# A change to a kernel

A Trainium2 kernel in raw Bass. Each change is traced through the code before it is run; then its result is given, and at the end why.

## The inputs

From the reference program:

~~~python
D_MODEL = 1024
BATCH = 1
SEQ = 128
DEPTH = 2
DEC_BATCH = 1
DEC_SEQ = 256
PAST_LEN = 128
GRID_W = 64
MLA_HEADS = 8
QK_NOPE_DIM = 64
QK_ROPE_DIM = 32
QK_HEAD_DIM = QK_NOPE_DIM + QK_ROPE_DIM
V_HEAD_DIM = 64
KV_LORA_RANK = 256
MLA_WIDTH = MLA_HEADS * V_HEAD_DIM
RET_HEADS = 4
RET_DK = 128
RET_DV = 128
RET_CHUNK = 128
RET_WIDTH = RET_HEADS * RET_DV
MIX_WIDTH = MLA_WIDTH + RET_WIDTH
IN_SIZES = (MLA_HEADS * QK_HEAD_DIM, KV_LORA_RANK, QK_ROPE_DIM,
            RET_HEADS * RET_DK, RET_HEADS * RET_DK, RET_HEADS * RET_DV, RET_WIDTH)
IN_COLS = sum(IN_SIZES)
D_FF = 2816
N_EXPERTS = 8
TOP_K = 2
EXPERT_FF = 1408
N_DENSE = (DEPTH + 1) // 2
N_MOE = DEPTH // 2
Q_BLOCK = 128
ROPE_BASE = 10000.0
EPS = 1e-6
kernel_name = "hybrid_mla_retention_diffusion_step"
~~~

The reference program's inputs, by name, type and shape:

~~~text
x_prompt: float32 [1, 128, 1024]
x_sample: float32 [1, 256, 1024]
cache_ckv: float32 [1, 2, 128, 256]
cache_krope: float32 [1, 2, 128, 32]
state_ret: float32 [1, 2, 2, 4, 128, 128]
c: float32 [1, 1024]
c_ctx: float32 [1024]
attn_norm: float32 [2, 1024]
ffn_norm: float32 [2, 1024]
w_ada: float32 [2, 1024, 6144]
b_ada: float32 [2, 6144]
w_in: float32 [2, 1024, 3104]
kv_norm: float32 [2, 256]
w_ukv: float32 [2, 256, 1024]
q_norm: float32 [2, 96]
k_norm: float32 [2, 96]
decay_logit: float32 [2, 2, 4]
w_out: float32 [2, 1024, 1024]
w_ffn_gate: float32 [1, 1024, 2816]
w_ffn_up: float32 [1, 1024, 2816]
w_ffn_down: float32 [1, 2816, 1024]
w_router: float32 [1, 1024, 8]
w_exp_gate: float32 [1, 8, 1024, 1408]
w_exp_up: float32 [1, 8, 1024, 1408]
w_exp_down: float32 [1, 8, 1408, 1024]
~~~

## The kernel

This version passes the check below. Parts that the changes do not touch are left out, as marked.

~~~python
import concourse.bass as bass
from concourse import mybir
from contextlib import ExitStack
P = 128
D = 1024
DK = D // P
NT = 3
TOK = NT * P
KIND = (0, 1, 1)
DEPTH = 2
HEADS, NOPE, ROPE = 8, 64, 32
HD = NOPE + ROPE
VD = 64
LORA = 256
RH, RD = 4, 128
Q, CKV, KRP, QR, KR, VR, GG = 0, 768, 1024, 1056, 1568, 2080, 2592
IN_COLS = 3104
# ... lines 18 to 21 left out
RING = 3
# ... lines 23 to 29 stand in the diff
EREM = EFF - EG * BLK
# ... lines 31 to 48 left out
N_CONST = _at
def hybrid_step(nc, x_prompt, x_sample, cache_ckv, cache_krope, state_ret, c, c_ctx, attn_norm, ffn_norm,
                w_ada, b_ada, w_in, kv_norm, w_ukv, q_norm, k_norm, decay_logit, w_out, w_ffn_gate,
                w_ffn_up, w_ffn_down, w_router, w_exp_gate, w_exp_up, w_exp_down, const_tab,
                y_prompt, y_sample, new_ckv, new_krope, new_state):
# ... lines 54 to 60 stand in the diff
        nonlocal n_split
# ... lines 62 to 65 left out
        chunks.append(dict(n=len(chunks), m=m, a=sum(q["m"] is None for q in chunks), src=src, size=size,
                           shape=shape, free=free))
# ... lines 68 to 71 left out
    def sem(name):
        return sems.enter_context(nc.semaphore(name))
    with sems:
        raw_full = [sem(f"raw_full{i}") for i in range(MRING)]
# ... lines 76 to 82 stand in the diff
        for k in range(DK):
            add_ada(0, 0, k)
        for l in range(DEPTH):
            a = 0
            for p in range(NB):
                c0 = IN_ORDER[p] * BLK
# ... lines 89 to 99 left out
            if l == 0:
# ... lines 101 to 106 left out
                chunks[-2]["free"] = (down_done, DENSE)
                chunks[-1]["free"] = (down_done, DENSE + 1)
# ... lines 109 to 115 stand in the diff
        ss_made, rstd_made, htok_made, hT_psum, hT_hi_made, hT_made = (sem(n) for n in (
            "ss_made", "rstd_made", "htok_made", "hT_psum", "hT_hi_made", "hT_made"))
        proj_made = sem("proj_made")
        wrow_loaded, ckv_ss, ckv_rstd, ckv_made, cache_stored = (sem(n) for n in (
# ... lines 120 to 128 left out
        q_sq, qk_ss, qk_rstd, qk_made, qk_rope, hT2_psum, headT_lo = (sem(n) for n in (
            "q_sq", "qk_ss", "qk_rstd", "qk_made", "qk_rope", "hT2_psum", "headT_lo"))
# ... lines 131 to 133 left out
        mT_psum, mT_hi, mT_made, x1_made = sem("mT_psum"), sem("mT_hi"), sem("mT_made"), sem("x1_made")
        gate_silu, act_made, acth_made, actl_made, x2_made = (sem(n) for n in (
            "gate_silu", "act_made", "acth_made", "actl_made", "x2_made"))
# ... lines 137 to 139 left out
        hth_made, htl_made = sem("hth_made"), sem("htl_made")
# ... lines 141 to 149 left out
        def sb(name, shape, dt=f32, where=None):
            return (where or mem).enter_context(nc.sbuf_tensor(name, shape, dt))
        with mem:
# ... lines 153 to 156 left out
            const = sb("const", [P, N_CONST])
            modsb = sb("modsb", [P, 2, 2, D])
            modg = sb("modg", [P, 2, D])
            nw = sb("nw", [P, D])
# ... lines 161 to 167 stand in the diff
            lg = sb("lg", [P, DEPTH, 8])
            lgt = sb("lgt", [P, 2, DEPTH * 8])
            dec = sb("dec", [P, 2, 8])
            wrow = sb("wrow", [P, LORA + 2 * HD])
# ... lines 172 to 189 left out
            mix = {}
            for l in range(DEPTH):
                with ExitStack() as ph:
                    proj = sb(f"proj{l}", [P, NT, IN_COLS], f32, ph)
                    m = {"proj": proj, "sqk": nw[:].rearrange("p (b h e) -> p b h e", b=2, h=HEADS)}
# ... lines 195 to 203 stand in the diff
                        m["kd"] = sb(f"kd{l}", [P, 4, RH, P], f32, a)
# ... lines 205 to 222 left out
            ffn = {}
# ... lines 224 to 230 stand in the diff
                ffn["actl"] = sb("factl", [P, 2, 2, TOK], f32r, ph)
                ffn["tmp"] = sb("ftmp", [P, 2, 512], f32, ph)
            moe = {}
            with ExitStack() as ph:
                moe["hth"] = sb("hth", [P, NT, D], f32r, ph)
                moe["htl"] = sb("htl", [P, NT, D], f32r, ph)
                moe["cmb"] = sb("cmb", [P, NT, 8], f32, ph)
                moe["posc"] = sb("posc", [P, NT, 8 * (1 + CHUNKS_OVER)], f32, ph)
                moe["over"] = sb("over", [1, 8 * CHUNKS_OVER], f32, ph)
# ... lines 240 to 248 stand in the diff
                    moe["r"] = sb("route", [P, 12, NT, 8], f32, a)
# ... lines 250 to 275 left out
                return 2 if k == KD - 1 else 1
# ... lines 277 to 287 stand in the diff
                eng.wait_ge(raw_full[k % MRING], 16 * before + 16 * sum(e_loads(q) for q in ring) * r)
# ... lines 289 to 303 left out
            def expert_free(r, k):
                if k < KD - 1:
                    return (eu_done, EG * r + k // 2 + 1) if k % 2 else (eg_done, EJ * r + k // 2 + 1)
# ... lines 307 to 312 stand in the diff
            SCATTER_AT = ((0,), (1,), (2,), (3,), (4, 5), ())
            def act_gather(act, s, r):
                for b in range(2):
                    act.wait_ge(gath_psum, 2 * r + b + 1)
                    s.activation(moe["xtok"][:, 512 * b:512 * (b + 1)], psum[2 * b][:], ACT.Copy).then_inc(xtok_made, 1)
# ... lines 318 to 656 left out
            def _(sp):
                def load(q, dst):
                    n = q["n"]
                    if n >= RING:
                        before = chunks[n - RING]
                        if before["m"] is None:
                            sp.wait_ge(ada_used, before["a"] + 1)
                        else:
                            sp.wait_ge(lo_made, before["m"] + 1)
                    sp.dma_start(dst, q["src"]).then_inc(raw_full[n % RING], 16)
# ... lines 667 to 673 stand in the diff
                    sp.wait_ge(lo_made, m0 - RING + 1 + 3 * it)
# ... lines 675 to 715 left out
            def _(pool):
                g = nc.gpsimd
                chain = [0]
                def link(ins):
                    chain[0] += 1
                    ins.then_inc(pool_chain, 1)
                    pool.wait_ge(pool_chain, chain[0])
                phase = [0]
                def barrier():
                    phase[0] += 1
# ... lines 726 to 771 stand in the diff
                    w = src.shape[-1]
                    g.tensor_tensor(dst, src, half[:, 0:w], ALU.pow).then_inc(out, 1)
                def norm_rstd(n):
                    for t in range(NT):
                        rstd(pstat[:, t:t + 1], stat[:, t:t + 1], 1.0 / D, ss_made, NT * n + t + 1, rstd_made)
                def rope(view, cosn, sinn, t, nh, dim, tmp, done):
                    w = dim // 4
                    cs = cst(cosn)[:, (t - 1) * dim:t * dim].unsqueeze(1).to_broadcast([P, nh, dim])
                    sn = cst(sinn)[:, (t - 1) * dim:t * dim].rearrange("p (g s w) -> p g s w", g=2, s=2)
                    t1 = tmp[:, 0, 0:nh * dim].rearrange("p (h d) -> p h d", h=nh)
                    t2 = tmp[:, 1, 0:nh * dim].rearrange("p (h g s w) -> p h g s w", h=nh, g=2, s=2)
                    v5 = view.rearrange("p h (g s w) -> p h g s w", g=2, s=2)
                    g.tensor_tensor(t1, view, cs, ALU.mult)
                    for gg in range(2):
                        for s in range(2):
                            last = g.tensor_tensor(t2[:, :, gg, s, :], v5[:, :, gg, 1 - s, :],
# ... lines 788 to 802 stand in the diff
                    if l:
                        pool.wait_ge(qk_rope, 2 * l)
# ... lines 805 to 811 stand in the diff
                        rstd(pstat[:, 8 + t:9 + t], stat[:, 8 + t:9 + t], 1.0 / LORA, ckv_ss, NT * l + t + 1, ckv_rstd)
                    pool.wait_ge(ckv_made, NT * l + 1)
                    g.dma_start(new_ckv[0, l], proj[:, 0, CKV:CKV + LORA]).then_inc(cache_stored, 16)
                    pool.wait_ge(proj_made, NB * NT * l + NT * 2)
# ... lines 816 to 819 left out
                    for kt in range(4):
                        src = kpe[:] if kt == 1 else proj[:, (0, 1, 1, 2)[kt], KRP:KRP + ROPE]
                        last = g.tensor_tensor(ktail[:, kt, :], src, wrow[:, LORA + HD + NOPE:], ALU.mult)
                    link(last)
                    for kt in (2, 3):
# ... lines 825 to 837 stand in the diff
                    for t in (1, 2):
                        pool.wait_ge(qk_made, 7 * l + t + 1)
# ... lines 840 to 845 stand in the diff
                        rstd(pstat[:, 16 + 4 * t:20 + 4 * t], stat[:, 16 + 4 * t:20 + 4 * t], 1.0 / RD, ro_ss,
                             NT * l + t + 1, ro_rstd)
                    barrier()
                    for d in range(2):
                        g.dma_start(new_state[0, l, d].rearrange("h d e -> d h e"), m["st"][:, d]).then_inc(state_stored, 16)
                    for kt in range(4):
                        o = 56 + 8 * kt
                        pool.wait_ge(qk_ss, 7 * l + 3 + kt + 1)
# ... lines 854 to 868 stand in the diff
                    dst = y_prompt[0] if t == 0 else y_sample[0, P * (t - 1):P * t, :]
                    g.dma_start(dst, x[:, t, :]).then_inc(y_stored, 16)
                pool.wait_ge(y_stored, 16 * NT)
                pool.wait_ge(cache_stored, 32 * DEPTH)
                pool.wait_ge(state_stored, 32 * DEPTH)
            @block.scalar
            def _(act):
# ... lines 876 to 878 left out
                def barrier():
                    phase[0] += 1
                    s.drain().then_inc(act_phase, 1)
                    for q in (pe_phase, pool_phase, dve_phase):
                        act.wait_ge(q, phase[0])
                def split_to(m):
                    while nxt[0] <= m and nxt[0] < len(splits):
                        q = splits[nxt[0]]
                        raw_wait(act, q["n"])
                        if pre_free(q["m"]):
                            act.wait_ge(*pre_free(q["m"]))
# ... lines 890 to 928 stand in the diff
                    norm(2 * l, m)
                    for p in range(NB):
                        split_to(min(IN[l, p]["m"] + 2, UKV[l]["m"]))
                        c0 = IN_ORDER[p] * BLK
# ... lines 933 to 936 left out
                        if p == 1:
                            act.wait_ge(proj_made, NB * NT * l + NT * 2)
                            for t in range(NT):
                                if t:
                                    act.wait_ge(ckv_ss, NT * l + t)
                                s.activation(m["sq"][:, 0:LORA], proj[:, t, CKV:CKV + LORA], ACT.Square,
                                             accum_out=stat[:, 8 + t:9 + t]).then_inc(ckv_ss, 1)
                        if p == 2:
                            act.wait_ge(dec_arg, l + 1)
# ... lines 946 to 965 stand in the diff
                        act.wait_ge(rT_psum, 2 * NT * l + 2 * t + 1)
                        s.activation(m["qrT"][:, t], psum[2 * t][:].rearrange("p (h i) -> p h i", h=RH), ACT.Copy).then_inc(rT_made, 1)
                    for t in range(NT):
                        s.activation(proj[:, t, GG:GG + 512], proj[:, t, GG:GG + 512], ACT.Silu).then_inc(silu_g, 1)
# ... lines 970 to 1003 left out
                    barrier()
                    for t in range(NT):
                        act.wait_ge(mT_psum, NT * l + t + 1)
                        for b in range(2):
# ... lines 1008 to 1013 stand in the diff
                    barrier()
                    norm(2 * l + 1, (ffn, moe)[l])
                    if l == 0:
                        def dense_split(off, it):
                            n0, m0 = DN + off, DM + off
                            raw_wait(act, n0, it)
                            act.wait_ge(*dense_free(off, it))
                            s.activation(whi[:, m0 % RING, :], raw[:, n0 % RING, :], ACT.Copy).then_inc(hi_made, 1)
                        def dense_evac(i, par):
                            for ft in range(2):
                                act.wait_ge(gate_done, 2 * i + ft + 1)
                                s.activation(ffn["sg"][:, ft, :], psum[6][:, 0:TOK], ACT.Silu).then_inc(gate_silu, 1)
                                act.wait_ge(act_made, 2 * i + ft + 1)
                                s.activation(ffn["acth"][:, par, ft, :], ffn["act"][:, ft, :], ACT.Copy).then_inc(acth_made, 1)
                        dense_evac(0, 0)
# ... lines 1029 to 1041 stand in the diff
                        s.activation(moe["wrh"][:], moe["wr"][:], ACT.Copy).then_inc(wr_hi, 1)
                        act.wait_ge(route_made, 1)
                        s.activation(moe["r"][:, 1, :, 0:1], moe["r"][:, 1, :, 0:1], ACT.Exp).then_inc(lg_exp, 1)
                        barrier()
# ... lines 1046 to 1053 left out
            def _(dve):
# ... lines 1055 to 1058 left out
                def link(ins):
                    chain[0] += 1
                    ins.then_inc(dve_chain, 1)
                    dve.wait_ge(dve_chain, chain[0])
                def barrier():
                    phase[0] += 1
                    v.drain().then_inc(dve_phase, 1)
                    for q in (pe_phase, pool_phase, act_phase):
                        dve.wait_ge(q, phase[0])
                def split_to(m):
                    while nxt[0] <= m and nxt[0] < len(splits):
                        q = splits[nxt[0]]
                        dve.wait_ge(hi_made, q["m"] + 1)
                        z = q["size"]
# ... lines 1073 to 1121 stand in the diff
                    def rows(name):
# ... lines 1123 to 1131 left out
                    for p in range(NB):
# ... lines 1133 to 1143 left out
                        if p == 4:
                            dve.wait_ge(dec_exp, 3 * (l + 1))
                            for d in range(2):
                                last = v.tensor_tensor(mtmp[:, d], mtmp[:, d],
                                                       cst("tri")[:, P * d:P * (d + 1)].unsqueeze(1).to_broadcast([P, RH, P]), ALU.mult)
# ... lines 1149 to 1168 stand in the diff
                        kr = proj[:, t, KR:KR + RH * RD].rearrange("p (h e) -> p h e", h=RH)
                        v.tensor_tensor(m["kd"][:, i], kr, dec[:, 0, RH * d:RH * (d + 1)].unsqueeze(2).to_broadcast([P, RH, RD]),
                                        ALU.mult).then_inc(kd_made, 1)
# ... lines 1172 to 1274 left out
                    for j in range(4):
                        split_to(OUT[l, j]["m"] + 2 if l == 0 else min(OUT[l, j]["m"] + 2, MM - 1))
                        for t in range(NT):
                            dve.wait_ge(out_psum, 12 * l + 3 * j + t + 1)
                            cs = slice(BLK * j, BLK * (j + 1))
                            n = 3 * j + t
                            if n >= 2:
# ... lines 1282 to 1288 stand in the diff
                    norm(2 * l + 1, (ffn, moe)[l])
                    if l == 0:
                        def dense_split(off, it):
                            n0, m0 = DN + off, DM + off
                            dve.wait_ge(hi_made, m0 + 1 + 3 * it)
                            v.tensor_tensor(wlo[:, m0 % RING, :], raw[:, n0 % RING, :], whi[:, m0 % RING, :].bitcast(f32),
                                            ALU.subtract).then_inc(lo_made, 1)
                        def dense_evac(i, par):
                            for ft in range(2):
# ... lines 1298 to 1301 left out
                                v.tensor_tensor(ffn["actl"][:, par, ft, :], ffn["act"][:, ft, :],
                                                ffn["acth"][:, par, ft, :].bitcast(f32), ALU.subtract).then_inc(actl_made, 1)
                        dense_evac(0, 0)
# ... lines 1305 to 1316 stand in the diff
                            if t:
                                dve.wait_ge(x2_made, t)
                            for hf in range(2):
                                dve.wait_ge(down_done, DENSE + 1)
                                cs = slice(512 * hf, 512 * (hf + 1))
# ... lines 1322 to 1327 stand in the diff
            @block.tensor
            def _(pe):
                mm = nc.tensor.matmul
                phase = [0]
                ada = [0]
                def barrier():
                    phase[0] += 1
                    nc.tensor.drain().then_inc(pe_phase, 1)
                    for q in (act_phase, pool_phase, dve_phase):
                        pe.wait_ge(q, phase[0])
# ... lines 1338 to 1353 left out
                def norm(n, m):
                    for t in range(NT):
# ... lines 1356 to 1367 stand in the diff
                    norm(2 * l, m)
# ... lines 1369 to 1586 left out
~~~

## The check

Each version is built for the chip and then run in the instruction-level simulator with its race detector on. The run must end, and the outputs must be finite and agree with the reference within bounds. A version can fail by a data race, a semaphore race, a deadlock, NaN or inf, wrong values, a read of memory that it has not written, or a refusal by the build. The simulator fills memory that was never written with NaN and refuses most reads of bytes that still belong to an earlier tile. The race detector takes semaphore waits and drains, with what follows from them, as order. Queue order serves between TensorE's matmuls and transposes, except in the row-tile case below; on another engine it does not order a compute instruction's write after an earlier compute instruction's read, whatever the distance. It also counts as data races, when nothing orders them, two engines on one PSUM bank and 32-partition quadrant, reads included; two matmuls from different row tiles of one tiling mode into one bank and quadrant; and two Pool instructions in which different Q7 cores both read or both write the same 16 partitions, the cores being counted from each operand's start partition. A wait on an engine's compute instruction covers its earlier compute instructions. Most reads of SBUF or PSUM bytes last written under another tensor's name are refused, padding included.

## Change 1, to the kernel above

~~~diff
--- before.py
+++ after.py
@@ -23,7 +23,7 @@
 BLK = 256
 ADA_COLS = 2048
 ADA_UNITS = 6 * D // ADA_COLS
-IN_ORDER = [3, 4, 5, 6, 7, 8, 0, 1, 2, 9, 10, 11, 12]
+IN_ORDER = [3, 4, 0, 1, 2, 5, 6, 7, 8, 9, 10, 11, 12]
 NB = len(IN_ORDER)
 DENSE = FF // BLK
 EG = EFF // BLK
@@ -54,7 +54,7 @@
     f32, f32r = mybir.dt.float32, mybir.dt.float32r
     i32, u32 = mybir.dt.int32, mybir.dt.uint32
     ACT, ALU, AX = mybir.ActivationFunctionType, mybir.AluOpType, mybir.AxisListType
-    mod_rows = nc.dram_tensor("mod_rows", (DEPTH * ADA_UNITS, 2, ADA_COLS), f32, kind="Internal").ap()
+    mod_rows = nc.dram_tensor("mod_rows", (DEPTH * ADA_UNITS, P, 512), f32, kind="Internal").ap()
     chunks = []
     n_split = 0
     def add(kind, src, size, shape, free=None):
@@ -76,7 +76,8 @@
         ada_used, hi_made, lo_made = sem("ada_used"), sem("hi_made"), sem("lo_made")
         proj_psum, ukv_psum, out_psum = sem("proj_psum"), sem("ukv_psum"), sem("out_psum")
         gate_done, up_done, down_done = sem("gate_done"), sem("up_done"), sem("down_done")
-        ada_extra = [2 if p % 3 == 0 else 1 for p in range(12)] + [0]
+        ada_extra = [0, 1, 2, 1, 1, 2, 1, 2, 1, 1, 2, 2, 0]
+        assert sum(ada_extra) == 2 * DK and len(ada_extra) == NB
         IN, UKV, OUT = {}, {}, {}
         def add_ada(l, u, k):
             add("plain", w_ada[l, P * k:P * (k + 1), ADA_COLS * u:ADA_COLS * (u + 1)], ADA_COLS, None)
@@ -109,7 +110,9 @@
         MN, MM = len(chunks), n_split
         assert MN % RING == 0 and MM % RING == 0
         splits = [q for q in chunks if q["m"] is not None]
-        setup_dma, setup_dve, setup_act = sem("setup_dma"), sem("setup_dve"), sem("setup_act")
+        c_loaded, ident_loaded, const_loaded = sem("c_loaded"), sem("ident_loaded"), sem("const_loaded")
+        c_silu, cT_psum, cT_made, sigmoid_made = sem("c_silu"), sem("cT_psum"), sem("cT_made"), sem("sigmoid_made")
+        spread_psum, shift_made = sem("spread_psum"), sem("shift_made")
         x_loaded, decay_loaded = sem("x_loaded"), sem("decay_loaded")
         bias_loaded, modrow_made, mod_stored, mod_loaded = sem("bias_loaded"), sem("modrow_made"), sem("mod_stored"), sem("mod_loaded")
         gate_loaded, scale_made = sem("gate_loaded"), sem("scale_made")
@@ -161,7 +164,7 @@
             brow = sb("brow", [P, 512])
             modrow = sb("modrow", [P, 512])
             cT = sb("cT", [P, DK, 32])
-            craw = sb("craw", [P, 2, DK])
+            craw = modg[0:2 * DK, 0, 0:P]
             stat = sb("stat", [P, 64])
             pstat = sb("pstat", [P, 128])
             half = sb("half", [P, 8])
@@ -195,9 +198,9 @@
                     with ExitStack() as a:
                         m["hTh"] = sb(f"hTh{l}", [P, DK, TOK], f32r, a)
                         m["hTl"] = sb(f"hTl{l}", [P, DK, TOK], f32r, a)
-                        m["htok"] = sb(f"htok{l}", [P, 2, D], f32, a)
-                        m["rt"] = sb(f"ropetmp{l}", [P, 2, 512], f32, a)
-                        m["sq"] = sb(f"sqtmp{l}", [P, HEADS * HD], f32, a)
+                        m["htok"] = sb(f"htok{l}", [P, NT, D], f32, a)
+                        m["rt"] = m["htok"][:, 1, :].rearrange("p (b n) -> p b n", b=2)
+                        m["sq"] = m["htok"][:, 2, 0:HEADS * HD]
                     with ExitStack() as a:
                         m["qrT"] = sb(f"qrT{l}", [P, NT, RH, P], f32, a)
                         m["krT"] = sb(f"krT{l}", [P, NT, RH, P], f32, a)
@@ -224,7 +227,7 @@
             with ExitStack() as ph:
                 ffn["hTh"] = sb("fhTh", [P, DK, TOK], f32r, ph)
                 ffn["hTl"] = sb("fhTl", [P, DK, TOK], f32r, ph)
-                ffn["htok"] = sb("fhtok", [P, 2, D], f32, ph)
+                ffn["htok"] = sb("fhtok", [P, NT, D], f32, ph)
                 ffn["sg"] = sb("fsg", [P, 2, TOK], f32, ph)
                 ffn["act"] = sb("fact", [P, 2, TOK], f32, ph)
                 ffn["acth"] = sb("facth", [P, 2, 2, TOK], f32r, ph)
@@ -240,9 +243,9 @@
                 moe["sorted"] = sb("sorted", [1, 8], f32, ph)
                 moe["extra"] = sb("extra", [1, 8], i32, ph)
                 with ExitStack() as a:
+                    moe["htok"] = sb("ehtok", [P, NT, D], f32, a)
                     moe["hTh"] = sb("ehTh", [P, DK, TOK], f32r, a)
                     moe["hTl"] = sb("ehTl", [P, DK, TOK], f32r, a)
-                    moe["htok"] = sb("ehtok", [P, 2, D], f32, a)
                     moe["wr"] = sb("wr", [P, DK, 8], f32, a)
                     moe["wrh"] = sb("wrh", [P, DK, 8], f32r, a)
                     moe["wrl"] = sb("wrl", [P, DK, 8], f32r, a)
@@ -277,11 +280,11 @@
             def pre_free(m):
                 return splits[m - RING]["free"] if m >= RING else None
             def dense_free(off, it):
-                if off == 2:
-                    return gate_done, 2 * it + 2
+                if off == 5:
+                    return gate_done, 2 * it + 4
                 if off == 3:
                     return up_done, 2 * it + 2
-                return down_done, it + (off - 3)
+                return down_done, it + 1
             def expert_wait(eng, r, k):
                 ring = [q for q in range(EK) if q % MRING == k % MRING]
                 before = MUSES[k % MRING] + sum(e_loads(q) for q in ring if q <= k)
@@ -307,6 +310,7 @@
                 if k == KD - 1:
                     return (eg_done, EJ * (r + 1))
                 return (ed_done, ED * r + (k - KD) + 1 + RING)
+            SPREAD_BANK = (0, 1, 2, 3, 4, 5, 7, 6)
             HEAD_BANK = (0, 0, 0, 0, 4, 0, 2)
             UKV_BANK = (2, 4, 6, 2)
             SCORE_BANK = (0, 1, 6)
@@ -667,7 +671,17 @@
                 def slot(q):
                     r = raw[:, q["n"] % RING, 0:q["size"]]
                     return r if q["shape"] is None else r.rearrange("p (k n) -> p k n", n=q["shape"])
-                for q in chunks[:DN]:
+                sp.dma_start(craw[0:DK, :], c_ctx.rearrange("(k p) -> k p", p=P)).then_inc(c_loaded, 16)
+                sp.dma_start(craw[DK:, :], c.rearrange("a (k p) -> (a k) p", p=P)).then_inc(c_loaded, 16)
+                sp.dma_start(ident, const_tab[:, 0:P]).then_inc(ident_loaded, 16)
+                for q in chunks[:DK - 2]:
+                    load(q, slot(q))
+                for t in range(NT):
+                    sp.dma_start(x[:, t, :], x_prompt[0] if t == 0 else x_sample[0, P * (t - 1):P * t, :]).then_inc(x_loaded, 16)
+                for q in chunks[DK - 2:DK]:
+                    load(q, slot(q))
+                sp.dma_start(const[:, P:], const_tab[:, P:]).then_inc(const_loaded, 16)
+                for q in chunks[DK:DN]:
                     load(q, slot(q))
                 def dense_load(off, it, src, shape):
                     n0, m0 = DN + off, DM + off
@@ -726,46 +740,41 @@
                     g.drain().then_inc(pool_phase, 1)
                     for s in (pe_phase, act_phase, dve_phase):
                         pool.wait_ge(s, phase[0])
-                g.dma_start(craw[:, 0, :], c_ctx.rearrange("(k p) -> p k", p=P), allow_slow_non_contiguous=True).then_inc(setup_dma, 16)
-                g.dma_start(craw[:, 1, :], c.rearrange("a (k p) -> p (a k)", p=P), allow_slow_non_contiguous=True).then_inc(setup_dma, 16)
-                g.dma_start(const[:], const_tab).then_inc(setup_dma, 16)
-                g.dma_start(x[:, 0, :], x_prompt[0]).then_inc(x_loaded, 16)
-                g.dma_start(x[:, 1:3, :], x_sample[0].rearrange("(t p) d -> p t d", p=P)).then_inc(x_loaded, 16)
                 g.dma_start(lgt[:, 0, :], decay_logit.rearrange("(o l) a h -> o (l a h)", o=1).to_broadcast([P, 16]))\
                     .then_inc(decay_loaded, 16)
                 g.memset(half[:], -0.5).then_inc(pool_chain, 1)
                 chain[0] += 1
                 pool.wait_ge(pool_chain, 1)
-                pool.wait_ge(setup_dma, 48)
                 def load_bias(u):
                     l, k = divmod(u, ADA_UNITS)
+                    src = b_ada[l, ADA_COLS * k:ADA_COLS * (k + 1)].rearrange("(j c) -> j c", j=4)
                     for j in range(4):
-                        c0 = ADA_COLS * k + 512 * j
-                        g.dma_start(brow[32 * j:32 * j + 2, :], b_ada[l:l + 1, c0:c0 + 512].to_broadcast([2, 512]))\
-                            .then_inc(bias_loaded, 16)
+                        g.dma_start(brow[32 * j:32 * j + 32, :], src[j:j + 1, :].to_broadcast([32, 512])).then_inc(bias_loaded, 16)
+                def stored(u):
+                    pool.wait_ge(mod_stored, 16 * u)
                 def store_mod(u):
                     pool.wait_ge(modrow_made, u + 1)
-                    for j in range(4):
-                        g.dma_start(mod_rows[u, :, 512 * j:512 * (j + 1)], modrow[32 * j:32 * j + 2, :])\
-                            .then_inc(mod_stored, 16)
+                    g.dma_start(mod_rows[u], modrow[:]).then_inc(mod_stored, 16)
                     if u + 1 < DEPTH * ADA_UNITS:
                         load_bias(u + 1)
-                    pool.wait_ge(mod_stored, 64 * (u + 1))
+                    stored(u)
                 def row(u, kind, h):
-                    return mod_rows[u, kind:kind + 1, D * h:D * (h + 1)].to_broadcast([P, D])
+                    return mod_rows[u].rearrange("(j q) c -> q j c", q=32)[kind:kind + 1, 2 * h:2 * h + 2, :].to_broadcast([P, 2, 512])
+                def halves(ap):
+                    return ap.rearrange("p (f c) -> p f c", f=2)
                 def load_sb(n):
                     l, s = divmod(n, 2)
                     base = ADA_UNITS * l
                     where = ((base, 0), (base, 1)) if s == 0 else ((base + 1, 1), (base + 2, 0))
                     for kind in range(2):
                         for b in range(2):
-                            g.dma_start(modsb[:, kind, b, :], row(where[b][0], kind, where[b][1])).then_inc(mod_loaded, 16)
+                            g.dma_start(halves(modsb[:, kind, b, :]), row(where[b][0], kind, where[b][1])).then_inc(mod_loaded, 16)
                     w = (attn_norm, ffn_norm)[s]
                     g.dma_start(nw[:], w[l:l + 1, :].to_broadcast([P, D])).then_inc(mod_loaded, 16)
                 def load_gate(l, s):
                     u, h = ((ADA_UNITS * l + 1, 0), (ADA_UNITS * l + 2, 1))[s]
                     for kind in range(2):
-                        g.dma_start(modg[:, kind, :], row(u, kind, h)).then_inc(gate_loaded, 16)
+                        g.dma_start(halves(modg[:, kind, :]), row(u, kind, h)).then_inc(gate_loaded, 16)
                 def rstd(dst, src, scale, ready, val, out):
                     pool.wait_ge(ready, val)
                     link(g.tensor_scalar(src, src, scale, EPS, ALU.mult, ALU.add))
@@ -788,15 +797,15 @@
                                                    sn[:, gg, s, :].unsqueeze(1).to_broadcast([P, nh, w]), ALU.mult)
                     link(last)
                     done(g.tensor_tensor(view, t1, tmp[:, 1, 0:nh * dim].rearrange("p (h d) -> p h d", h=nh), ALU.add))
-                pool.wait_ge(setup_dve, 2)
                 load_bias(0)
-                store_mod(0)
-                load_sb(0)
+                g.dma_start(nw[:], attn_norm[0:1, :].to_broadcast([P, D])).then_inc(mod_loaded, 16)
+                pool.wait_ge(modrow_made, 1)
+                load_bias(1)
+                norm_rstd(0)
+                pool.wait_ge(const_loaded, 16)
                 for l in range(DEPTH):
                     m = mix[l]
                     proj = m["proj"]
-                    if l == 1:
-                        load_sb(2)
                     g.dma_start(wrow[:, 0:LORA], kv_norm[l:l + 1, :].to_broadcast([P, LORA])).then_inc(wrow_loaded, 16)
                     g.dma_start(wrow[:, LORA:LORA + HD], q_norm[l:l + 1, :].to_broadcast([P, HD])).then_inc(wrow_loaded, 16)
                     g.dma_start(wrow[:, LORA + HD:], k_norm[l:l + 1, :].to_broadcast([P, HD])).then_inc(wrow_loaded, 16)
@@ -805,7 +814,6 @@
                         pool.wait_ge(qk_made, 7 * l)
                     g.dma_start(cc[:], cache_ckv[0, l]).then_inc(ckvc_loaded, 16)
                     g.dma_start(kpe[:], cache_krope[0, l]).then_inc(ckvc_loaded, 16)
-                    norm_rstd(2 * l)
                     pool.wait_ge(htok_made, NT * 2 * l + NT)
                     g.dma_start(S0, state_ret[0, l].rearrange("a h d e -> d a h e")).then_inc(s0_loaded, 16)
                     for t in range(NT):
@@ -825,13 +833,6 @@
                         rope(ktail[:, kt:kt + 1, :], "cosm", "sinm", kt - 1, 1, ROPE, m["rt"], link)
                     pool.wait_ge(tail_ss, l + 1)
                     g.tensor_scalar(pstat[:, 28:32], stat[:, 56:60], 1.0 / HD, EPS, ALU.mult, ALU.add).then_inc(tail_eps, 1)
-                    for part, pos in ((QR, 4), (KR, 6)):
-                        pool.wait_ge(proj_made, NB * NT * l + NT * pos)
-                        for t in (1, 2):
-                            v = proj[:, t, part:part + RH * RD].rearrange("p (h d) -> p h d", h=RH)
-                            rope(v, "cosr", "sinr", t, RH, RD, m["rt"], link)
-                    store_mod(ADA_UNITS * l + 1)
-                    load_gate(l, 0)
                     for t in range(NT):
                         o = 32 + 8 * t
                         rstd(pstat[:, o:o + 8], pstat[:, o:o + 8], 1.0 / HD, qk_ss, 7 * l + t + 1, qk_rstd)
@@ -840,6 +841,13 @@
                         v = proj[:, t, Q:Q + HEADS * HD].rearrange("p (h d) -> p h d", h=HEADS)[:, :, NOPE:HD]
                         rope(v, "cosm", "sinm", t, HEADS, ROPE, m["rt"], lambda ins: ins.then_inc(qk_rope, 1))
                         pool.wait_ge(qk_rope, 2 * l + t)
+                    for part, pos in ((QR, 7), (KR, 9)):
+                        pool.wait_ge(proj_made, NB * NT * l + NT * pos)
+                        for t in (1, 2):
+                            v = proj[:, t, part:part + RH * RD].rearrange("p (h d) -> p h d", h=RH)
+                            rope(v, "cosr", "sinr", t, RH, RD, m["rt"], link)
+                    store_mod(ADA_UNITS * l + 1)
+                    load_gate(l, 0)
                     store_mod(ADA_UNITS * l + 2)
                     barrier()
                     for t in range(NT):
@@ -854,15 +862,19 @@
                         link(g.tensor_scalar(pstat[:, o:o + 8], pstat[:, o:o + 8], 1.0 / HD, pstat[:, 28 + kt:29 + kt], ALU.mult, ALU.add))
                         g.tensor_tensor(pstat[:, o:o + 8], pstat[:, o:o + 8], half[:], ALU.pow).then_inc(qk_rstd, 1)
                     pool.wait_ge(state_stored, 32 * (l + 1))
+                    barrier()
+                    load_sb(2 * l + 1)
                     if l == 0:
                         store_mod(ADA_UNITS)
-                    barrier()
-                    load_sb(2 * l + 1)
+                    norm_rstd(2 * l + 1)
                     barrier()
                     load_gate(l, 1)
                     if l == 1:
                         g.dma_start(moe["wr"][:], w_router[0].rearrange("(k p) n -> p k n", p=P)).then_inc(wr_loaded, 16)
-                    norm_rstd(2 * l + 1)
+                    if l == 0:
+                        pool.wait_ge(htok_made, NT * 2)
+                        load_sb(2)
+                        norm_rstd(2)
                     barrier()
                 for t in range(NT):
                     pool.wait_ge(x2_made, NT + t + 1)
@@ -890,39 +902,35 @@
                         z = q["size"]
                         s.activation(whi[:, q["m"] % RING, 0:z], raw[:, q["n"] % RING, 0:z], ACT.Copy).then_inc(hi_made, 1)
                         nxt[0] += 1
-                act.wait_ge(setup_dma, 48)
-                act.wait_ge(setup_dve, 1)
-                for v in range(2):
-                    s.activation(cT[:, :, v:v + 1].rearrange("p k o -> p (k o)"), craw[:, v, :], ACT.Silu).then_inc(setup_act, 1)
+                act.wait_ge(c_loaded, 32)
+                s.activation(craw, craw, ACT.Silu).then_inc(c_silu, 1)
                 act.wait_ge(decay_loaded, 16)
                 s.activation(lgt[:, 1, :], lgt[:, 0, :], ACT.Abs).then_inc(act_chain, 1)
                 act.wait_ge(act_chain, 1)
                 s.activation(lgt[:, 1, :], lgt[:, 1, :], ACT.Exp, scale=-1.0).then_inc(act_chain, 1)
                 act.wait_ge(act_chain, 2)
-                s.activation(lgt[:, 1, :], lgt[:, 1, :], ACT.Ln, bias=1.0).then_inc(setup_act, 1)
+                s.activation(lgt[:, 1, :], lgt[:, 1, :], ACT.Ln, bias=1.0).then_inc(sigmoid_made, 1)
+                def squares(n, m, ready):
+                    for t in range(NT):
+                        act.wait_ge(*ready(t))
+                        s.activation(m["htok"][:, t, :], x[:, t, :], ACT.Square, accum_out=stat[:, t:t + 1]).then_inc(ss_made, 1)
                 def norm(n, m):
-                    def square(t):
-                        if t == 0 and n == 0:
-                            act.wait_ge(x_loaded, 32)
-                        if t >= 2:
-                            act.wait_ge(hT_psum, NT * n + t - 1)
-                            if n == 3:
-                                act.wait_ge(htl_made, t - 1)
-                        s.activation(m["htok"][:, t % 2, :], x[:, t, :], ACT.Square,
-                                     accum_out=stat[:, t:t + 1]).then_inc(ss_made, 1)
-                    square(0)
-                    square(1)
                     for t in range(NT):
                         if n == 3:
                             act.wait_ge(htok_made, NT * n + t + 1)
-                            s.activation(moe["hth"][:, t, :], m["htok"][:, t % 2, :], ACT.Copy).then_inc(hth_made, 1)
+                            s.activation(moe["hth"][:, t, :], m["htok"][:, t, :], ACT.Copy).then_inc(hth_made, 1)
                         act.wait_ge(hT_psum, NT * n + t + 1)
                         for b in range(2):
                             s.activation(m["hTh"][:, 4 * b:4 * b + 4, P * t:P * (t + 1)],
                                          psum[2 * t + b][:].rearrange("p (c i) -> p c i", c=4), ACT.Copy)\
                                 .then_inc(hT_hi_made, 1)
-                        if t == 0:
-                            square(2)
+                squares(0, mix[0], lambda t: (x_loaded, 16 * NT))
+                for i in range(4):
+                    kind, hf = divmod(i, 2)
+                    act.wait_ge(spread_psum, 4 * kind + 3 + hf)
+                    s.activation(modsb[:, kind, 0, 512 * hf:512 * (hf + 1)], psum[SPREAD_BANK[4 * kind + 2 + hf]][:], ACT.Copy)\
+                        .then_inc(shift_made, 1)
+                split_to(IN[0, 0]["m"] + 1)
                 for l in range(DEPTH):
                     m = mix[l]
                     proj = m["proj"]
@@ -946,20 +954,20 @@
                             s.activation(sbflat[:, 0:1024], sbflat[:, 0:1024], ACT.Exp).then_inc(dec_exp, 1)
                             s.activation(sbflat[:, 1024:2048], sbflat[:, 1024:2048], ACT.Exp).then_inc(dec_exp, 1)
                             s.activation(dec[:], dec[:], ACT.Exp).then_inc(dec_exp, 1)
-                        if p == 3:
+                        if p == 2:
                             act.wait_ge(ckvc_loaded, 32 * (l + 1))
                             for kt in range(4):
                                 src = kpe[:] if kt == 1 else proj[:, (0, 1, 1, 2)[kt], KRP:KRP + ROPE]
                                 act.wait_ge(ckv_ss, NT * (l + 1))
                                 last = s.activation(m["sq"][:, ROPE * kt:ROPE * (kt + 1)], src, ACT.Square, accum_out=stat[:, 56 + kt:57 + kt])
                             last.then_inc(tail_ss, 1)
-                        if 9 <= p < 9 + NT:
-                            t = p - 9
-                            act.wait_ge(proj_made, NB * NT * l + NT * 9)
+                        if 5 <= p < 5 + NT:
+                            t = p - 5
+                            act.wait_ge(proj_made, NB * NT * l + NT * 5)
                             act.wait_ge(tail_ss, l + 1)
                             if t:
                                 act.wait_ge(qk_ss, 7 * l + t)
-                            s.activation(m["sq"][:], proj[:, t, Q:Q + HEADS * HD], ACT.Square).then_inc(q_sq, 1)
+                            s.activation(m["sq"], proj[:, t, Q:Q + HEADS * HD], ACT.Square).then_inc(q_sq, 1)
                     split_to(UKV[l]["m"])
                     barrier()
                     for t in range(NT):
@@ -1008,6 +1016,9 @@
                             s.activation(m["mTh"][:, 4 * b:4 * b + 4, P * t:P * (t + 1)],
                                          psum[2 * t + b][:].rearrange("p (c i) -> p c i", c=4), ACT.Copy).then_inc(mT_hi, 1)
                     split_to(OUT[l, 3]["m"] + (2 if l == 0 else 0))
+                    squares(2 * l + 1, (ffn, moe)[l], lambda t: (x1_made, 12 * l + 9 + t + 1))
+                    if l == 0:
+                        split_to(DM + 2)
                     if l == 1:
                         for k in range(RING):
                             expert_hi(act, s, 0, k, static=True)
@@ -1029,13 +1040,14 @@
                         with act.Fori(0, (DENSE - 1) // 2) as b:
                             for h in range(2):
                                 i = 2 * b + h
-                                dense_split(2, i)
                                 dense_split(3, i)
                                 dense_split(4, i)
                                 dense_evac(2 * b + (h + 1), (h + 1) % 2)
-                        dense_split(5, DENSE - 2)
+                                dense_split(5, i)
                         nxt[0] = DM + 3 * DENSE
                         split_to(IN[1, 0]["m"] + 1)
+                        squares(2, mix[1], lambda t: (x2_made, t + 1))
+                        split_to(IN[1, 0]["m"] + 2)
                         barrier()
                     else:
                         act.wait_ge(wr_loaded, 16)
@@ -1073,49 +1085,69 @@
                         v.tensor_tensor(wlo[:, q["m"] % RING, 0:z], raw[:, q["n"] % RING, 0:z],
                                         whi[:, q["m"] % RING, 0:z].bitcast(f32), ALU.subtract).then_inc(lo_made, 1)
                         nxt[0] += 1
-                v.memset(cT[:], 0.0).then_inc(setup_dve, 1)
-                v.memset(brow[:], 0.0).then_inc(setup_dve, 1)
-                dve.wait_ge(setup_act, 3)
+                link(v.memset(cT[:], 0.0))
+                dve.wait_ge(cT_psum, 1)
+                v.tensor_copy(cT[:, :, 0:2], psum[5][:, 0:2 * DK].rearrange("p (v k) -> p k v", v=2)).then_inc(cT_made, 1)
+                dve.wait_ge(sigmoid_made, 1)
                 link(v.tensor_scalar(lg[:].rearrange("p l d -> p (l d)"), lgt[:, 0, :], 0.0, None, ALU.min))
                 link(v.tensor_tensor(lg[:].rearrange("p l d -> p (l d)"), lg[:].rearrange("p l d -> p (l d)"), lgt[:, 1, :],
                                      ALU.subtract))
                 def make_modrow(u):
                     dve.wait_ge(ada_used, DK * (u + 1))
                     dve.wait_ge(bias_loaded, 64 * (u + 1))
-                    if u:
-                        dve.wait_ge(mod_stored, 64 * u)
+                    if u > 1:
+                        dve.wait_ge(mod_stored, 16 * (u - 1))
+                    elif u == 1:
+                        dve.wait_ge(spread_psum, 8)
                     v.tensor_tensor(modrow[:], psum[6 + u % 2][:], brow[:], ALU.add).then_inc(modrow_made, 1)
                 def make_scale(n):
-                    dve.wait_ge(mod_loaded, 80 * (n + 1))
+                    dve.wait_ge(mod_loaded, 16 + 80 * n)
                     for kind in range(2):
                         last = v.scalar_tensor_tensor(out=modsb[:, kind, 1, :], in0=modsb[:, kind, 1, :], scalar=1.0,
                                                       in1=nw[:], op0=ALU.add, op1=ALU.mult)
                     link(last)
-                def norm(n, m, after0=None):
-                    for t in range(NT):
-                        h = m["htok"][:, t % 2, :]
+                def norm(n, m, between=None):
+                    def scale(t):
+                        h = m["htok"][:, t, :]
                         dve.wait_ge(rstd_made, NT * n + t + 1)
+                        if n == 0:
+                            dve.wait_ge(shift_made, 4 if t else 2)
                         link(v.scalar_tensor_tensor(out=h, in0=x[:, t, :], scalar=pstat[:, t:t + 1],
                                                     in1=modsb[:, KIND[t], 1, :], op0=ALU.mult, op1=ALU.mult))
                         v.tensor_tensor(h, h, modsb[:, KIND[t], 0, :], ALU.add).then_inc(htok_made, 1)
+                    def low(t):
                         if n == 3:
                             dve.wait_ge(hth_made, t + 1)
-                            v.tensor_tensor(moe["htl"][:, t, :], h, moe["hth"][:, t, :].bitcast(f32),
+                            v.tensor_tensor(moe["htl"][:, t, :], m["htok"][:, t, :], moe["hth"][:, t, :].bitcast(f32),
                                             ALU.subtract).then_inc(htl_made, 1)
-                        if t == 0 and after0:
-                            after0()
                         for b in range(2):
                             dve.wait_ge(hT_hi_made, 2 * NT * n + 2 * t + b + 1)
                             c = slice(4 * b, 4 * b + 4)
                             v.tensor_tensor(m["hTl"][:, c, P * t:P * (t + 1)],
                                             psum[2 * t + b][:].rearrange("p (c i) -> p c i", c=4),
                                             m["hTh"][:, c, P * t:P * (t + 1)].bitcast(f32), ALU.subtract).then_inc(hT_made, 1)
+                    scale(0)
+                    scale(1)
+                    low(0)
+                    scale(2)
+                    if between:
+                        between()
+                    low(1)
+                    low(2)
                 make_modrow(0)
+                dve.wait_ge(mod_loaded, 16)
+                for i in range(4):
+                    kind, hf = divmod(i, 2)
+                    dve.wait_ge(spread_psum, 4 * kind + hf + 1)
+                    cs = slice(512 * hf, 512 * (hf + 1))
+                    last = v.scalar_tensor_tensor(out=modsb[:, kind, 1, cs], in0=psum[SPREAD_BANK[4 * kind + hf]][:], scalar=1.0,
+                                                  in1=nw[:, cs], op0=ALU.add, op1=ALU.mult)
+                link(last)
+                dve.wait_ge(const_loaded, 16)
                 for l in range(DEPTH):
                     m = mix[l]
                     proj = m["proj"]
-                    make_scale(2 * l)
-                    norm(2 * l, m)
+                    norm(2 * l, m, lambda: split_to(IN[l, 0]["m"] + 1))
                     dve.wait_ge(htok_made, NT * (2 * l + 1))
                     lgl = lg[:, l, :]
                     lgb = lgl.rearrange("p (d h) -> p d h", d=2).unsqueeze(3).to_broadcast([P, 2, RH, P])
@@ -1149,20 +1181,21 @@
                             v.tensor_scalar(dec[:, 0, :], dec[:, 0, :], RD ** -0.5, None, ALU.mult)
                             link(last)
                             link(v.tensor_tensor(maskT, maskT, mtmp[:, 1], ALU.add))
-                        if 10 <= p < 10 + NT:
-                            t = p - 10
+                        if 6 <= p < 6 + NT:
+                            t = p - 6
                             dve.wait_ge(q_sq, NT * l + t + 1)
-                            v.tensor_reduce(pstat[:, 32 + 8 * t:40 + 8 * t], m["sq"][:].rearrange("p (h d) -> p h d", h=HEADS),
+                            v.tensor_reduce(pstat[:, 32 + 8 * t:40 + 8 * t], m["sq"].rearrange("p (h d) -> p h d", h=HEADS),
                                             axis=AX.X, op=ALU.add).then_inc(qk_ss, 1)
+                        if 8 <= p < 8 + NT:
+                            t = p - 8
+                            src = proj[:, t, Q:Q + HEADS * HD].rearrange("p (h d) -> p h d", h=HEADS)
+                            dve.wait_ge(qk_rstd, 7 * l + t + 1)
+                            link(v.tensor_tensor(src, src, pstat[:, 32 + 8 * t:40 + 8 * t].unsqueeze(2).to_broadcast([P, HEADS, HD]), ALU.mult))
+                            v.tensor_tensor(src, src, wrow[:, LORA:LORA + HD].unsqueeze(1).to_broadcast([P, HEADS, HD]),
+                                            ALU.mult).then_inc(qk_made, 1)
                         if p == 7:
                             make_modrow(ADA_UNITS * l + 1)
                     split_to(UKV[l]["m"])
-                    for t in range(NT):
-                        src = proj[:, t, Q:Q + HEADS * HD].rearrange("p (h d) -> p h d", h=HEADS)
-                        dve.wait_ge(qk_rstd, 7 * l + t + 1)
-                        link(v.tensor_tensor(src, src, pstat[:, 32 + 8 * t:40 + 8 * t].unsqueeze(2).to_broadcast([P, HEADS, HD]), ALU.mult))
-                        v.tensor_tensor(src, src, wrow[:, LORA:LORA + HD].unsqueeze(1).to_broadcast([P, HEADS, HD]),
-                                        ALU.mult).then_inc(qk_made, 1)
                     make_modrow(ADA_UNITS * l + 2)
                     barrier()
                     for i, (t, d) in enumerate(((0, 0), (0, 1), (1, 0), (2, 1))):
@@ -1282,7 +1315,9 @@
                                 dve.wait_ge(x1_made, 12 * l + n - 1)
                             link(v.tensor_tensor(m["tmp"][:, n % 2, :], psum[3 * (j % 2) + t][:, 0:BLK], modg[:, KIND[t], cs], ALU.mult))
                             v.tensor_tensor(x[:, t, cs], x[:, t, cs], m["tmp"][:, n % 2, :], ALU.add).then_inc(x1_made, 1)
-                    if l == 1:
+                    if l == 0:
+                        split_to(DM + 2)
+                    else:
                         for k in range(RING):
                             expert_lo(dve, v, 0, k)
                     barrier()
@@ -1305,12 +1340,12 @@
                         with dve.Fori(0, (DENSE - 1) // 2) as b:
                             for h in range(2):
                                 i = 2 * b + h
-                                dense_split(2, i)
                                 dense_split(3, i)
                                 dense_split(4, i)
                                 dense_evac(2 * b + (h + 1), (h + 1) % 2)
-                        dense_split(5, DENSE - 2)
+                                dense_split(5, i)
                         nxt[0] = DM + 3 * DENSE
+                        make_scale(2)
                         split_to(IN[1, 0]["m"] + 1)
                         dve.wait_ge(gate_loaded, 64)
                         for t in range(NT):
@@ -1322,6 +1357,7 @@
                                 link(v.tensor_tensor(ffn["tmp"][:, hf, :], psum[2 * t + hf][:], modg[:, KIND[t], cs], ALU.mult))
                                 last = v.tensor_tensor(x[:, t, cs], x[:, t, cs], ffn["tmp"][:, hf, :], ALU.add)
                             last.then_inc(x2_made, 1)
+                        split_to(IN[1, 0]["m"] + 2)
                         barrier()
                     else:
                         dve_moe(dve, v, link, barrier)
@@ -1356,12 +1392,19 @@
                         pe.wait_ge(htok_made, NT * n + t + 1)
                         for c_ in range(DK):
                             last = nc.tensor.transpose(psum[2 * t + c_ // 4][:, P * (c_ % 4):P * (c_ % 4 + 1)],
-                                                       m["htok"][:, t % 2, P * c_:P * (c_ + 1)], ident)
+                                                       m["htok"][:, t, P * c_:P * (c_ + 1)], ident)
                         last.then_inc(hT_psum, 1)
-                pe.wait_ge(setup_act, 2)
-                pe.wait_ge(setup_dve, 2)
+                pe.wait_ge(ident_loaded, 16)
+                pe.wait_ge(c_silu, 1)
+                nc.tensor.transpose(psum[5][:, 0:2 * DK], craw, ident[0:2 * DK, 0:2 * DK]).then_inc(cT_psum, 1)
+                pe.wait_ge(cT_made, 1)
                 for k in range(DK):
                     ada_chunk()
+                pe.wait_ge(modrow_made, 1)
+                for i, bank in enumerate(SPREAD_BANK):
+                    kind, b, hf = i // 4, 1 - i // 2 % 2, i % 2
+                    r0 = 32 * (2 * b + hf) + kind
+                    mm(psum[bank][:], ident[:, r0:r0 + 1].to_broadcast([P, P]), modrow[:], start=True, stop=True).then_inc(spread_psum, 1)
                 for l in range(DEPTH):
                     m = mix[l]
                     proj = m["proj"]
~~~

### Trace

1. The hunks, in order.
   - `IN_ORDER` moves blocks 0-2 (Q) to positions 2-4.
   - `mod_rows` becomes (12,128,512).
   - `ada_extra` is redrawn and the setup semaphores are replaced.
   - `craw` becomes a view of `modg`.
   - `htok` gets NT slots, with `rt` and `sq` as views of slots 1 and 2.
   - moe `htok` is placed earlier.
   - `dense_free` and `SPREAD_BANK` change.
   - SP takes the c, ident, x and const loads.
   - Pool: full-row bias and stores, unit 0 never stored, `norm_rstd` and `load_sb(2)` moved, Q rope before QR/KR rope.
   - ACT: `squares` hoisted, Q squares at p 5-7, shift copies.
   - DVE: split `norm`, scale read from PSUM, Q norm at p 8-10.
   - Dense loop: off 2 becomes off 5 at the trip's end.
   - PE: transpose of c and eight spread matmuls.

2. Setup. Are all of `cT` and `brow` written? `link(v.memset(cT[:], 0.0))` precedes the copy into columns 0:2. Row v*8+k of `craw` becomes column (v k), which matches `"p (v k) -> p k v"`. PE waits `c_silu`, `ident_loaded` and `cT_made`. `load_bias` writes 32 rows for each of four j, so 128 rows and 64 counts per unit, matching `64 * (u + 1)`. The removed memset of `brow` is covered.

3. Spread. i=0,1 have b=1 (scale), r0 = 64 and 96; i=2,3 have b=0, r0 = 0 and 32; kind 1 adds one. The one-hot stationary copies row r0 to all partitions, and all 128 rows of `modrow` are finite. DVE waits counts 1,2,5,6 and ACT waits 3,4,7,8, each for its own bank.

4. Can PE overwrite a spread bank that is still being read? Bank 6 (i=7) follows `modrow_made` 1, so DVE's read of it is over; bank 5 follows `cT_made`. Norm transposes reuse banks 0-5: t=0 needs `htok_made` 1, which follows all scale reads and `shift_made` 2; t=1 needs `shift_made` 4. Ada unit 1 uses bank 7 only after all three transposes, so ACT has finished there. The Trainium skill warns that two engines on one bank and quadrant collide, reads included; no such pair is left.

5. Store counts. Unit 0 is not stored, so `store_mod(u)` brings `mod_stored` to 16u, equal to `stored(u)`. `make_modrow` waits 16(u-1) for u>1, and `spread_psum` 8 for u=1. `mod_rows[0]` has no reader: `load_sb(0)` is gone, and n=1 reads units 1 and 2. `mod_loaded` is 16, 96, 176, 256, equal to 16+80n. `row` gives [P,2,512] from rows 32j+kind, the rows DVE filled.

6. Ada order. The sum is 0+1+2+1+1+2+1+2+1+1+2+2 = 16, as asserted. Eight extras are used by the end of p=6, so `make_modrow` at p==7 finds its unit. With a block's extras following the block, ACT's pre-barrier `split_to(IN[1, 0]["m"] + 2)` needs IN0, IN1, one ada, IN2; loading IN2 needs only IN0 consumed. The placement lies in left-out lines; the zeros at p=0 and p=12 fit it.

7. Block positions. Q is blocks 0-2, complete at count 5. QR (1056 to 1567) needs blocks 4,5,6, count 7. KR (1568 to 2079) needs 6,7,8, and block 8 is ninth, count 9. The waits 5, 7 and 9 agree.

8. Does the Q chain cycle? ACT squares t at p=5,6,7; DVE reduces t=2 at p=8 before waiting `qk_rstd` for t=0. Pool makes all three rstd values, then ropes t=1,2 after `qk_made`. Pool's earlier need is `tail_ss`, now at ACT p==2, where count 2 has been met since p==1. `store_mod(1)` waits a modrow made at p==7. No cycle appears.

9. `sq` and `rt` share `htok`. ACT first writes `sq` at p==1, after waiting `hT_psum` for t=2 in `norm`. Pool first uses `rt` after `proj_made` 6, which follows the transposes. Both are views of one tensor, so ownership does not change. Successive Pool ropes are separated by `link` or by the `qk_rope` wait.

10. Early squares before a barrier: whose bytes? `proj` takes 3*3104*4 = 37248 bytes. ffn `htok` starts at 24576 and ends at 36864, inside `proj`, whose readers finished before the out projection. moe `htok` begins after 24576 plus small tables; it can pass 37248 only in slot 2, by a little, and that slot waits `x1_made` 12l+12, when `tmp` and the out matmuls are finished. `mix[1]` `htok` lies at 37248+24576 = 61824 and above; ffn ends at 24576+12288+3072+3072+6144+6144+4096 = 59392. The early write touches no live ffn tile.

11. Dense ring. The frees imply off 2 is gate i+1, off 3 up i+1, off 4 down i, off 5 gate i+2 except at the last trip. Off 5 replaces gate i+1, so `gate_done` 2i+4 is right, and `dense_evac(i+1)` has already waited that far. Off 4 keeps `down_done` i+1. Counts: `split_to(DM + 2)` gives `hi_made` DM+3; at i=0 off 3 makes DM+4 and off 5 DM+6; i=4 gives DM+16 to DM+18; i=9 ends at DM+33, matching `nxt`. DM+2 replaces the last OUT chunk, whose matmuls precede the barrier, so the early split can finish.

12. Layer crossing. Pool waits `htok_made` 6 before `load_sb(2)`, so norm 1 has read `modsb`. `make_scale(2)` waits 176, then x2 feeds `squares(2)` and `norm_rstd(2)`. The call for odd n lies in left-out lines, after the barrier that precedes `load_sb`. Norm 3: `scale(1)` before `low(0)` is safe because `htok` has three slots; ACT waits `htok_made`, DVE waits `hth_made`.

13. `craw` in `modg`: `load_gate(0, 0)` rewrites it only after `store_mod(1)`, well after PE's transpose. `const_loaded` is waited by Pool and DVE; PE and ACT constant uses in left-out lines are not shown to lack order.

14. The riskiest accesses are ACT's early `htok` writes, closed by `x1_made`/`x2_made` and the byte sums, and bank 7, closed by `shift_made` 4. No fault was met, so the forecast is a pass, with some doubt from the unseen chunk order.

Verdict before the run: it passes the check (chance of passing: 77 in 100).

### Result

The version passed the check.

## Why change 1 passed

A near version failed with a semaphore race:

~~~text
SemaphoreRace: Activation (I-1072) waits for semaphore $124 x_loaded >= 16, which can be met by SP (I-64) (incremented it to 16) and also by SP (I-66) (incremented it to 48): on hardware the wait may pass after either.
~~~

From that version to this one:

~~~diff
--- before.py
+++ after.py
@@ -77,5 +77,6 @@
         proj_psum, ukv_psum, out_psum = sem("proj_psum"), sem("ukv_psum"), sem("out_psum")
         gate_done, up_done, down_done = sem("gate_done"), sem("up_done"), sem("down_done")
-        ada_extra = [2 if p % 3 == 0 else 1 for p in range(12)] + [0]
+        ada_extra = [0, 1, 2, 1, 1, 2, 1, 2, 1, 1, 2, 2, 0]
+        assert sum(ada_extra) == 2 * DK and len(ada_extra) == NB
         IN, UKV, OUT = {}, {}, {}
         def add_ada(l, u, k):
@@ -924,5 +925,5 @@
                                          psum[2 * t + b][:].rearrange("p (c i) -> p c i", c=4), ACT.Copy)\
                                 .then_inc(hT_hi_made, 1)
-                squares(0, mix[0], lambda t: (x_loaded, 16 * (t + 1)))
+                squares(0, mix[0], lambda t: (x_loaded, 16 * NT))
                 for i in range(4):
                     kind, hf = divmod(i, 2)
@@ -930,5 +931,5 @@
                     s.activation(modsb[:, kind, 0, 512 * hf:512 * (hf + 1)], psum[SPREAD_BANK[4 * kind + 2 + hf]][:], ACT.Copy)\
                         .then_inc(shift_made, 1)
-                split_to(IN[0, 0]["m"] + 2)
+                split_to(IN[0, 0]["m"] + 1)
                 for l in range(DEPTH):
                     m = mix[l]
~~~

The near version broke at the x loads, which were two on Pool and became three on SP. SP issues them in one loop, each adding 16 to `x_loaded`, with nothing making one finish before the next starts. An intermediate value therefore does not say which tile has landed.

The version waits for the total before each of the three squares: `squares(0, mix[0], lambda t: (x_loaded, 16 * NT))`, that is 48, which only all three loads together can reach.

The near version had `(x_loaded, 16 * (t + 1))`. Its t=0 wait of 16 was meant for the first load, but the message says it "can be met by SP (I-64) (incremented it to 16) and also by SP (I-66) (incremented it to 48)". ACT could then square `x[:, 0, :]` before its bytes arrive.

The rule comes from the message, and the Trainium skill's DMA page supports it: when two DMAs in flight share a semaphore, early completions of the later one can fill the count, and issue order on a queue does not order completion.

The other differing lines, `ada_extra` and `split_to(IN[0, 0]["m"] + 1)`, are not named by the message; what they would do alone is not run.

On a chip. No chip run of this version is shown, and a pass in the simulator leaves that open.

The trace in hindsight. The forecast was right, but no step tested `x_loaded`, the wait on which the near version failed. Step 1 only listed the x loads, and step 14 named other accesses as riskiest. Steps 3 to 5 did close real risks of the spread and the store counts.

Step 1 is false where it gives `mod_rows` as (12,128,512): `ADA_UNITS` is 6 * 1024 // 2048 = 3, so `DEPTH * ADA_UNITS` is 6 and the shape is (6,128,512); no later step uses the 12.

Step 8 holds where it says `tail_ss` is "now at ACT p==2, where count 2 has been met since p==1": the `proj_made` count of 2 blocks is waited at p==1, which covers the KRP block, and the branch itself waits `ckv_ss` and `ckvc_loaded`.

Steps 6, 10 and 12 leaned partly on left-out lines: the chunk placement, the tables ahead of moe `htok`, and the odd norm. The pass settles those doubts for the simulator.

To carry over. When several DMAs issued without waits between them add to one semaphore, check that each consumer waits for the total of all that may be in flight, not for an intermediate count meant to name one of them.
